# A change to a kernel

A Trainium2 kernel in raw Bass. Each change is traced through the code before it is run; then its result is given, and at the end why.

## The inputs

From the reference program:

~~~python
D_MODEL = 1024
BATCH = 1
SEQ = 256
DEPTH = 2
N_CONV_LAYERS = DEPTH // 2
N_MLA_LAYERS = DEPTH - N_CONV_LAYERS
CONV_WIDTH = 3
V_HEAD_DIM = 128
N_HEADS = D_MODEL // V_HEAD_DIM
QK_NOPE_DIM = 128
QK_ROPE_DIM = 64
KV_LORA_RANK = D_MODEL // 4
Q_LORA_RANK = 3 * D_MODEL // 8
D_FF = -(-8 * D_MODEL // (3 * 256)) * 256
ROPE_THETA = 10000.0
RMS_EPS = 1e-6
Q_BLOCK = 128
DEPTH_2 = 1
EPS = 1e-6
GRID_W = 64
D_MIX = D_MODEL
GLA_HEADS = 4
GLA_DK = 64
GLA_DV = 128
GLA_KEY_WIDTH = GLA_HEADS * GLA_DK
GLA_WIDTH = GLA_HEADS * GLA_DV
GLA_GATE_RANK = 16
GLA_GATE_NORM = 16.0
GLA_CHUNK = 64
ATT_HEADS = 8
ATT_KV_HEADS = 2
ATT_HEAD_DIM = 64
ATT_WIDTH = ATT_HEADS * ATT_HEAD_DIM
ATT_KV_WIDTH = ATT_KV_HEADS * ATT_HEAD_DIM
N_GROUPS = 8
EXPERTS_PER_GROUP = 8
N_EXPERTS = N_GROUPS * EXPERTS_PER_GROUP
TOP_K = 2
D_EXPERT = 512
MOE_BLOCK = 128
D_IN = 2336
_drawn_inputs = setup_inputs
def setup_inputs(seed=0):
    out = dict(first_inputs(seed))
    for name, value in second_inputs(seed + 1).items():
        if name != "x":
            out[name + "_2"] = value
    return out
def setup_inputs(seed=0):
    import zlib
    import numpy as np
    out = dict(_drawn_inputs(seed))
    spreads = {}
    factors = {'conv_ffn_norm_g': 3.571,
     'kv_norm_g': 6.471,
     'kv_latent_norm_g': 5.748,
     'mla_norm_g': 8.0,
     'mla_q_norm_g': 8.0,
     'mla_ffn_norm_g': 3.34,
     'gla_up_fwd_bias_2': 3.766,
     'gla_up_bwd_bias_2': 4.036,
     'gla_out_gain_2': 4.461,
     'q_norm_gain_2': 3.543,
     'k_norm_gain_2': 4.444,
     'att_out_gain_2': 4.831,
     'norm2_gain_2': 2.947,
     'b_group_2': 8.0,
     'b_expert_2': 7.219,
     'final_gain_2': 2.826}
    for name, (base, spread) in spreads.items():
        noise = np.random.default_rng([zlib.crc32(name.encode()), seed]).standard_normal(out[name].shape)
        drawn = base * np.exp(spread * noise) if base else spread * noise
        out[name] = __import__('jax').numpy.asarray(drawn.astype(out[name].dtype))
    for name, factor in factors.items():
        out[name] = (out[name] * factor).astype(out[name].dtype)
    return out
~~~

## The kernel

This version passes the check below. Parts that the changes do not touch are left out, as marked.

~~~python
import concourse.bass as bass
from concourse import mybir
import numpy as np
F32 = mybir.dt.float32
F32R = mybir.dt.float32r
I32 = mybir.dt.int32
U32 = mybir.dt.uint32
ALU = mybir.AluOpType
ACT = mybir.ActivationFunctionType
AX = mybir.AxisListType.X
P = 128
T = 256
TT = T // P
D = 1024
KD = D // P
EPS = 1e-6
DFF = 2816
JC = D // 256
JF = DFF // 256
# ... lines 20 to 32 left out
QUAD = P // CAP
BIG_NEG = -3.0e38
# ... lines 35 to 41 stand in the diff
U_CONV = 0
N_CONV = 4 * JC
U_FFN1 = U_CONV + N_CONV
N_FFN = 3 * JF
U_MLA = U_FFN1 + N_FFN
N_MLA = 14
U_FFN2 = U_MLA + N_MLA
U_WIN = U_FFN2 + N_FFN
N_WIN = 10
U_WOUT = U_WIN + N_WIN
U_MOE = U_WOUT + 4
# ... lines 53 to 55 left out
for _name, _n in (("conv_norm", 8), ("conv_w", 24), ("ffn1_norm", 8), ("kv_norm", 8), ("mla_norm", 8),
                  ("ffn2_norm", 8), ("norm1", 8), ("kv_latent", 2), ("q_norm", 3), ("att_out", 4),
                  ("up_f_bias", 2), ("up_b_bias", 2), ("gla_out", 1), ("final_norm", 8), ("norm2", 8)):
    ROWS[_name] = _at
    _at += _n
NROWS = _at
# ... lines 62 to 68 stand in the diff
NCONST = _at
N_EYE = CONST["iota"][0]
def shape_constants():
    c = np.zeros((P, NCONST), np.float32)
    def put(name, a):
        at, n = CONST[name]
        c[:, at:at + n] = a
    p = np.arange(P)
    put("ident", np.eye(P))
    put("iota", np.arange(64)[None, :] + 0 * p[:, None])
    put("before", p[:, None] < p[None, :])
    put("ones", 1.0)
    tri = np.where(p[None, :] <= p[:, None], 0.0, BIG_NEG)
    put("causal", np.concatenate([tri, np.zeros((P, P)), tri], axis=1))
# ... lines 83 to 89 stand in the diff
        row, col = (t // 64).astype(np.float32), (t % 64).astype(np.float32)
        ang = np.concatenate([row[:, None] * inv, col[:, None] * inv], axis=1).astype(np.float32)
        at = CONST["ax_cos"][0] + 32 * tt
        c[:, at:at + 32] = np.cos(ang)
        at = CONST["ax_sin"][0] + 32 * tt
        c[:, at:at + 32] = np.sin(ang)
    freq = np.float32(10000.0) ** (-np.arange(0, 64, 2, dtype=np.float32) / np.float32(64))
    put("freq", freq[None, :] + 0 * p[:, None])
    put("half", -0.5)
    return c
def program(nc, a, consts_d, out):
    sems, chained = {}, {}
    def s(name):
        name = chained.get(name, name)
        if name not in sems:
            sems[name] = nc.alloc_semaphore(name)
        return sems[name]
    stages = {}
    for kind, runs in (
# ... lines 109 to 122 left out
        base = 0
        for tag, n in runs:
            stages[f"{tag}_{kind}"] = (f"all_{kind}", base)
            base += n
    for sem, runs in (
# ... lines 128 to 130 left out
        base = 0
        for tag, n in runs:
            stages[tag], chained[tag] = (sem, base), sem
            base += n
    def mark(name, n):
        sem, base = stages.get(name, (name, 0))
        return s(sem), base + n
    def sb(name, shape, dt=F32):
# ... lines 139 to 152 stand in the diff
    assert nc.lookup_mloc(wr).addr + 4 * KD * (NG + NE) >= behind + 4 * D
# ... lines 154 to 167 stand in the diff
          for q, name in enumerate(("oT_hi", "oT_lo"))]
    def const(name):
        at, n = CONST[name]
        return cst[:, at:at + n]
    ident = const("ident")
    def col(name, i=0):
        return pcol[:, ROWS[name] + i:ROWS[name] + i + 1]
    def wk(at, n):
        assert at + n <= WORK
        return work[:, at:at + n]
    def bank(b, n=512, at=0):
        return ps[:, b, at:at + n]
    def num(u, i=None):
        return u if i is None else i * RAW + u
    def load(sp, u, unit, i=None):
        src, n = unit
        if u >= RAW:
            sp.wait_ge(s("raw_read"), num(u - RAW + 1, i))
        sp.dma_start(raw[:, u % RAW, 0:n], src).then_inc(s(f"raw_full{u % RAW}"), 16)
    def load_pair(sp, q, unit):
        if q < 2:
# ... lines 189 to 240 stand in the diff
        return pe.matmul(out_ap, stat_lo, mov_hi, start=False, stop=last, skip_group_check=True)
    def keep_busy(pe, n, b):
        for _ in range(n):
            pe.matmul(bank(b), zeros[:, :], zeros[:, None, :].broadcast_to([P, 4, P]), start=True, stop=True, skip_group_check=True)
    def by_channel(pe, u, out_bank, x, i=None, ready=None, halves=False):
        if halves:
            pe.wait_ge(s("first_lo"), 1)
        else:
            unit_ready(pe, u, i)
        hi, lo = weights(u, KD, 256)
        for f in range(2):
            for k in range(KD):
                if halves and f == 0 and k == KD // 2:
                    unit_ready(pe, u, i)
                if ready is not None and f == 0 and k % 2 == 0:
                    pe.wait_ge(*mark(ready, k // 2 + 1))
                last = passes(pe, bank(out_bank, T, f * T), hi[:, k, f * P:(f + 1) * P], lo[:, k, f * P:(f + 1) * P],
                              x[0][:, k, :], x[1][:, k, :], k == 0, k == KD - 1)
        last.then_inc(s("used"), 1)
    def by_token(pe, u, outs, x, chunks, k, c, n, first, last_unit, cols=None, i=None, between=None, ready=None, tiles=range(TT)):
        unit_ready(pe, u, i)
        hi, lo = weights(u, k, c)
        for tt in tiles:
            for part in range(len(outs[tt])):
                for q, ch in enumerate(chunks):
                    if ready is not None and tt == 0 and part == 0 and q % 2 == 0:
                        pe.wait_ge(*mark(ready, ch // 2 + 1))
                    cs = slice(part * n, part * n + n) if cols is None else cols
                    last = passes(pe, outs[tt][part], x[0][:, ch, tt * P:(tt + 1) * P], x[1][:, ch, tt * P:(tt + 1) * P],
                                  hi[:, q, cs], lo[:, q, cs], first and q == 0, last_unit and q == len(chunks) - 1)
                if between is not None and (tt, part) in ((0, 1), (1, 0)):
                    last.then_inc(s("all_acc"), 1)
                    if tt:
                        between()
# ... lines 275 to 280 stand in the diff
            pe.wait_ge(*mark(f"{prev}_h", 3))
        for tt in range(TT):
            for part in range(2):
                pe.matmul(ACC[tt][part][:, 0:P], zeros[:, :], zeros[:, :], start=True, stop=False, skip_group_check=True)
# ... lines 285 to 287 left out
        return a[name][bass.ds(q, 1)].rearrange("a p n -> p (a n)"), a[name].shape[2]
    def conv_unit(kind, j):
# ... lines 290 to 299 stand in the diff
            size[4 * j + q] = UNIT
    for u in range(U_FFN1, U_MLA):
        size[u] = UNIT
    for q, (_, n) in enumerate(mla_units):
        size[U_MLA + q] = n
    for u in range(U_FFN2, U_WIN):
        size[u] = UNIT
    for q, (_, n) in enumerate(win_units):
        size[U_WIN + q] = n
    for q in range(4):
        size[U_WOUT + q] = UNIT
    def ahead_hi(act, u):
        split_hi(act, u + SPLIT, size[u + SPLIT])
    def ahead_lo(dve, u):
        split_lo(dve, u + SPLIT, size[u + SPLIT])
    zeros = sb("zeros", [P, P], F32R)
    sel = sb("sel", [P, TT, P])
# ... lines 317 to 334 left out
        for tt in range(TT):
# ... lines 336 to 339 left out
        pool.tensor_tensor(small[:, 4 + tt:5 + tt], small[:, 2 + tt:3 + tt], const("half")[:, 0:1], ALU.pow).then_inc(s("all_rstd"), 1)
    def norm_pool(pool, tag):
        for tt in range(TT):
# ... lines 343 to 350 left out
        for tt in range(TT):
# ... lines 352 to 354 left out
        for tt in range(TT):
# ... lines 356 to 374 left out
    def add_sums(dve, units_done, prev, split=None):
        for q in range(3):
            if split is not None and q % 2 == 0:
                last = lo_half(dve, split, q // 2)
                if q:
                    last.then_inc(s("raw_read"), 1)
# ... lines 381 to 391 left out
    def both_rstd_pool(pool, tag, at=4):
        pool.wait_ge(*mark(f"{tag}_mean", 1))
        pool.tensor_tensor(small[:, at:at + 2], small[:, 2:4], const("half")[:, 0:1].broadcast_to([P, 2]), ALU.pow).then_inc(s("all_rstd"), 1)
# ... lines 395 to 397 left out
        for tt in range(TT):
# ... lines 399 to 402 left out
        for tt in range(TT):
# ... lines 404 to 410 left out
    def operand_act(act, tag, psum_tag, banks, gain, dst, first=0, at=0, also=None):
        for b, (pb, n) in enumerate(banks):
            act.wait_ge(*mark(psum_tag, at + b + 1))
            if also is not None:
                act.wait_ge(*mark(also, b + 1))
            for q in range(n):
                k = first + 2 * b + q
                last = act.activation(dst[0][:, k, :], bank(pb, T, q * T), ACT.Copy, scale=gain(2 * b + q))
            last.then_inc(s("all_hi"), 1)
    def operand_dve(dve, tag, banks, gain, dst, first=0):
        for b, (pb, n) in enumerate(banks):
            dve.wait_ge(*mark(f"{tag}_hi", b + 1))
            for q in range(n):
                k = first + 2 * b + q
                last = dve.scalar_tensor_tensor(dst[1][:, k, :], bank(pb, T, q * T), gain(2 * b + q),
                                                dst[0][:, k, :].bitcast(F32), ALU.mult, ALU.subtract)
            last.then_inc(s("all_lo"), 1)
    NORM_BANKS = [(0, 2), (1, 2), (2, 2), (3, 2)]
# ... lines 429 to 437 left out
    def parameter_columns(pe, part, b):
# ... lines 439 to 443 left out
        pe.transpose(bank(b, n), work[0:n, ROW_AT + P * part:ROW_AT + P * part + P], ident[0:n, 0:n]).then_inc(s("pcol_T"), 1)
# ... lines 445 to 481 left out
    def conv_act(act):
# ... lines 483 to 488 left out
        for j in range(JC):
            u = conv_first_unit(j)
            def a_hi():
                act.wait_ge(s("cv_y"), 2 * j + 2)
                if j >= 2:
                    act.wait_ge(s("used"), conv_out_unit(j - 2) + 1)
                act.activation(aT_hi[:, j % 2].rearrange("p f t -> p (f t)"), wk(CV + 2048, 512), ACT.Copy)\
                    .then_inc(s("cv_ahi"), 1)
# ... lines 497 to 499 left out
            act.activation(wk(CV, 512), bank(conv_bank(j, 0)), ACT.Copy).then_inc(s("cv_c"), 1)
            ahead_hi(act, u)
            ahead_hi(act, u + 1)
            if j == JC - 1:
                a_hi()
            ahead_hi(act, u + 2)
            if j < JC - 1:
                a_hi()
            if j:
# ... lines 509 to 516 stand in the diff
        dve.tensor_copy(pcol[:, 0:N_FIRST], bank(7, N_FIRST)).then_inc(s("pcol"), 1)
        first_lo(dve)
        dve.wait_ge(s("pcol"), 1)
        operand_dve(dve, "cvx", NORM_BANKS, lambda k: col("conv_norm", k), xT)
        for u in range(1, SPLIT):
            split_lo(dve, u, size[u])
        dve_step(dve, dve.memset(wk(CV + 512, 2 * ZP), 0.0))
        for j in range(JC):
# ... lines 525 to 527 left out
            w = [[col("conv_w", 8 * tap + 2 * j + f) for tap in range(3)] for f in range(2)]
# ... lines 529 to 532 left out
            def a_lo():
                dve.wait_ge(s("cv_ahi"), j + 1)
                dve.tensor_tensor(aT_lo[:, j % 2].rearrange("p f t -> p (f t)"), wk(CV + 2048, 512),
                                  aT_hi[:, j % 2].rearrange("p f t -> p (f t)").bitcast(F32), ALU.subtract)\
                    .then_inc(s("cv_alo"), 1)
# ... lines 538 to 554 left out
            if j == ROWS_AT:
# ... lines 556 to 558 left out
                gain = pcol[:, ROWS["norm1"]:ROWS["norm1"] + KD]
                dve.tensor_tensor(gain, gain, pcol[:, ROWS["final_norm"]:ROWS["final_norm"] + KD], ALU.mult).then_inc(s("norm1_gain"), 1)
            if j == JC - 1:
                a_lo()
            ahead_lo(dve, u + 2)
            if j < JC - 1:
                a_lo()
            if 0 < j < JC - 1:
                ahead_lo(dve, u + 3)
            if j == ROWS_AT:
                rope_tables_dve(dve)
    FG = 4096
    def ffn_pe(pe, n, base):
        t = f"ffn{n}"
        prev, after = (("cv", "mla"), ("mla", "n1"))[n - 1]
        other_rows(pe, prev, t)
        def up(u, parity, i=None, ready=None):
            by_channel(pe, u, 2 * parity, xT, i, ready)
            if ready is not None:
                clear_acc(pe, prev)
                rstd_rows_pe(pe, t, RB_BANK)
            by_channel(pe, u + 1, 2 * parity + 1, xT, i)
            if ready is not None:
                pe.wait_ge(s("rb"), rb_turns[t])
        def down(u, slot_j, jj, i=None, last_block=False):
            pe.wait_ge(s(f"{t}_alo"), jj)
            last = by_token(pe, u, ACC, (aT_hi[:, slot_j], aT_lo[:, slot_j]), [0, 1], 2, D, 512, False, last_block, i=i,
                            between=first_rows(pe, t, after) if last_block else None)
            last.then_inc(s("used"), 1)
        up(base, 0, ready=f"{t}x_lo")
        with pe.Fori(0, (JF - 1) // 2) as i:
            for q in range(2):
                up(base + 2 + 3 * q, (1 + q) % 2, i)
                down(base + 4 + 3 * q, q % 2, i * 2 + (1 + q), i)
        down(base + N_FFN - 1, (JF - 1) % 2, JF, last_block=True)
    def ffn_act(act, n, base, prev, gain):
        t = f"ffn{n}"
        squares_act(act, prev, t, 0)
        operand_act(act, f"{t}x", f"{t}_T", NORM_BANKS, gain, xT)
        squares_act(act, prev, t, 1)
        ahead_hi(act, base - 1)
        def gate(jj):
            act.wait_ge(s(f"{t}_g"), jj)
            act.activation(wk(FG, 512), wk(FG + 1024, 512), ACT.Silu).then_inc(s(f"{t}_silu"), 1)
        def a_hi(slot_j, jj, used, i=None):
            act.wait_ge(s(f"{t}_a"), jj)
            if used is not None:
                act.wait_ge(s("used"), num(used, i))
            act.activation(aT_hi[:, slot_j].rearrange("p f t -> p (f t)"), wk(FG + 512, 512), ACT.Copy)\
                .then_inc(s(f"{t}_ahi"), 1)
        ahead_hi(act, base)
        ahead_hi(act, base + 1)
        gate(1)
        a_hi(0, 1, None)
        with act.Fori(0, (JF - 1) // 2) as i:
            for q in range(2):
                u = base + 2 + 3 * q
                split_hi(act, u + SPLIT, UNIT, i)
                gate(i * 2 + (2 + q))
                a_hi((1 + q) % 2, i * 2 + (2 + q), u, i)
                split_hi(act, u + SPLIT + 1, UNIT, i)
                split_hi(act, u + SPLIT + 2, size[u + SPLIT + 2], i)
    def ffn_dve(dve, n, base, gain, prev):
        t = f"ffn{n}"
        add_sums(dve, base, prev, base + 1)
        operand_dve(dve, f"{t}x", NORM_BANKS, gain, xT)
        both_rstd_dve(dve, t)
        rstd_rows_dve(dve, t, 4)
        ahead_lo(dve, base - 1)
# ... lines 628 to 631 left out
        def gate(u, parity, jj0, i=None):
            dve.wait_ge(s("used"), num(u + 1, i))
            if jj0 is not None:
                dve.wait_ge(s(f"{t}_silu"), jj0)
            dve.tensor_tensor(two(wk(FG + 1024, 512)), two(bank(2 * parity)), rb2(2), ALU.mult).then_inc(s(f"{t}_g"), 1)
        def gated(u, parity, jj, jj0, i=None):
            dve.wait_ge(s("used"), num(u + 2, i))
            if jj0 is not None:
                dve.wait_ge(s(f"{t}_ahi"), jj0)
                dve.wait_ge(s(f"{t}_alo"), jj0)
            dve.tensor_tensor(two(wk(FG + 512, 512)), two(bank(2 * parity + 1)), rb2(2), ALU.mult).then_inc(s(f"{t}_u"), 1)
            dve.wait_ge(s(f"{t}_u"), jj)
            dve.wait_ge(s(f"{t}_silu"), jj)
            dve.tensor_tensor(wk(FG + 512, 512), wk(FG + 512, 512), wk(FG, 512), ALU.mult).then_inc(s(f"{t}_a"), 1)
        def a_lo(slot_j, jj):
            dve.wait_ge(s(f"{t}_ahi"), jj)
            dve.tensor_tensor(aT_lo[:, slot_j].rearrange("p f t -> p (f t)"), wk(FG + 512, 512),
                              aT_hi[:, slot_j].rearrange("p f t -> p (f t)").bitcast(F32), ALU.subtract)\
                .then_inc(s(f"{t}_alo"), 1)
        ahead_lo(dve, base)
        gate(base, 0, None)
        gated(base, 0, 1, None)
        a_lo(0, 1)
        with dve.Fori(0, (JF - 1) // 2) as i:
            for q in range(2):
                u = base + 2 + 3 * q
                split_lo(dve, u + SPLIT - 1, UNIT, i)
                gate(u, (1 + q) % 2, i * 2 + (1 + q), i)
                split_lo(dve, u + SPLIT, UNIT, i)
                gated(u, (1 + q) % 2, i * 2 + (2 + q), i * 2 + (1 + q), i)
                a_lo((1 + q) % 2, i * 2 + (2 + q))
                split_lo(dve, u + SPLIT + 1, UNIT, i)
    def rstd_dve(dve, tag, groups, at, n):
        for first, count, width in groups:
            last = dve.tensor_scalar(small[:, at + first - groups[0][0]:at + first - groups[0][0] + count],
                                     small[:, first:first + count], 1.0 / width, EPS, ALU.mult, ALU.add)
        last.then_inc(s("all_mean"), 1)
# ... lines 669 to 678 left out
    CHL = (xT_hi, xT_lo)
# ... lines 680 to 688 left out
        for tt in range(TT):
# ... lines 690 to 716 left out
    def mla_pe(pe):
        u = U_MLA
        other_rows(pe, "ffn1", "mla")
        for q in range(2):
            by_token(pe, u + q, [[bank(4, QR)], [bank(5, QR)]], xS, range(4 * q, 4 * q + 4), 4, QR, QR,
                     q == 0, q == 1, ready="mlaq_lo").then_inc(s("used"), 1)
        def latents(q):
            by_token(pe, u + 2 + q, [[bank(6, 320)], [bank(7, 320)]], xT, range(4 * q, 4 * q + 4), 4, 320, 320,
                     q == 0, q == 1, ready="mlax_lo").then_inc(s("used"), 1)
# ... lines 726 to 820 left out
        for tt in range(TT):
# ... lines 822 to 829 left out
        for half in range(2):
# ... lines 831 to 853 left out
    def mla_act(act):
# ... lines 855 to 875 left out
        def queries_read(done, first, heads, b):
            act.wait_ge(*done)
            act.activation(wk(QN + T * first, T * heads), ps[:, b:b + heads // 2, :].rearrange("p b n -> p (b n)"), ACT.Copy).then_inc(s("qn_read"), 1)
        def keys_read(q, b):
            act.wait_ge(s("keys"), q + 1)
            act.activation(wk(KN + 1024 * q, 1024), ps[:, b:b + 2, :].rearrange("p b n -> p (b n)"), ACT.Copy).then_inc(s("kn_read"), 1)
        def rotated_read(half):
            act.wait_ge(s("qpe_T"), half + 1)
            act.activation(wk(QPT + 512 * half, 512), bank(half), ACT.Copy).then_inc(s("qpt"), 1)
        def head(t):
# ... lines 886 to 894 left out
            if 1 <= t <= HEADS:
# ... lines 896 to 899 left out
                act.activation(wk(PT + 384 * (v % 2), 384), bank(2, 384), ACT.Copy).then_inc(s("pt_read"), 1)
            if t >= 2:
                v = t - 2
                act.wait_ge(s("att"), v + 1)
                act.activation(xT_hi[:, v, :], bank(3, T, T * (v % 2)), ACT.Copy).then_inc(s("at_hi"), 1)
# ... lines 905 to 908 left out
        act.activation(wk(KPT, T), bank(3, T), ACT.Copy).then_inc(s("kpt"), 1)
# ... lines 910 to 912 left out
        for half in range(2):
# ... lines 914 to 931 left out
    def mla_dve(dve):
# ... lines 933 to 941 left out
        for tt in range(TT):
# ... lines 943 to 950 left out
        for tt in range(TT):
# ... lines 952 to 956 left out
        for tt in range(TT):
# ... lines 958 to 966 left out
        def values_read(unit, q):
            dve.wait_ge(s("used"), unit + 1)
# ... lines 969 to 1019 left out
        ahead_lo(dve, u + 11)
    GROW = 9216
# ... lines 1022 to 1028 stand in the diff
        for tt in range(TT):
            dve.tensor_tensor(h[:, tt, :], h[:, tt, :], wk(GROW, D), ALU.mult).then_inc(s("gained"), 1)
# ... lines 1031 to 1035 left out
        for tt in range(TT):
            dve.tensor_scalar(h[:, tt, :], h[:, tt, :], small[:, 4 + tt:5 + tt], None, ALU.mult).then_inc(s("normed_h"), 1)
        dve.wait_ge(*mark("n1_rstd", 1))
        dve_step(dve, dve.tensor_tensor(small[:, SCALES:SCALES + 2], small[:, 24:26], small[:, 4:6], ALU.mult))
        rstd_rows_dve(dve, "n1", SCALES)
# ... lines 1041 to 1047 stand in the diff
            act.activation(wk(D * tt, D), h[:, tt, :], ACT.Square, accum_out=small[:, 6 + tt:7 + tt]).then_inc(s("all_ssq"), 1)
    def end1_pool(pool):
        both_rstd_pool(pool, "end1")
        pool.wait_ge(*mark("n1_mean", 1))
        pool.tensor_tensor(small[:, 24:26], small[:, 22:24], const("half")[:, 0:1].broadcast_to([P, 2]), ALU.pow).then_inc(s("all_rstd"), 1)
    GQ, GK, GV, SG, ZT, QK, AV = 2048, 2560, 3072, 4096, 5120, 5632, 6912
# ... lines 1054 to 1062 left out
    REF = (CH // 2 - 1, CH // 2)
    LAST = (CH - 1, 0)
# ... lines 1065 to 1075 stand in the diff
        unit_ready(pe, u + 3)
        hi, lo = weights(u + 3, KD, 160)
# ... lines 1078 to 1093 stand in the diff
        halves(8, 4, 0)
        pe.wait_ge(s("qk"), 1)
# ... lines 1096 to 1101 left out
        for tt in range(TT):
# ... lines 1103 to 1130 left out
        for odd in (1, 0):
# ... lines 1132 to 1146 left out
        for tt in range(TT):
# ... lines 1148 to 1167 left out
        for tt in range(TT):
# ... lines 1169 to 1175 left out
    def win_act(act):
# ... lines 1177 to 1181 left out
        for tt in range(TT):
# ... lines 1183 to 1202 left out
        for tt in range(TT):
# ... lines 1204 to 1209 left out
        act.activation(wk(KT, T), bank(2, T), ACT.Copy).then_inc(s("akt"), 1)
# ... lines 1211 to 1217 left out
        for tt in range(TT):
# ... lines 1219 to 1225 left out
        for at, first, n in parts:
# ... lines 1227 to 1229 left out
        for at, first, n in parts:
# ... lines 1231 to 1237 left out
    def rope_tabs_pool(pool):
        pool.wait_ge(s("rowp"), 16 * 4)
        for kind in range(2):
            even, odd = (rowp[:, 64 * kind:64 * kind + 64].rearrange("p (c e) -> p c e", e=2)[:, :, e] for e in range(2))
# ... lines 1242 to 1256 left out
        for tt in range(TT):
# ... lines 1258 to 1262 left out
        for tt in range(TT):
# ... lines 1264 to 1346 left out
    def gla_states_dve(dve):
# ... lines 1348 to 1351 left out
        for q in range(3):
            for d in range(2):
                n = q + 1 if d == 0 else 2 - q
                m = n - 1 if d == 0 else n + 1
                for r in range(2):
# ... lines 1357 to 1359 left out
                    else:
                        prev = wk(A[(5, 8)[d]] + 256 * (m - 1 if d == 0 else m) + DV * r, DV)
                        at = A[2] + 512 * d + T * r + CH * m + LAST[d]
                        last = dve.scalar_tensor_tensor(dst, prev, work[:, at:at + 1], added(d, m, r), ALU.mult, ALU.add)
# ... lines 1364 to 1366 left out
    def gla_sum_dve(dve):
        dve.wait_ge(*mark("past_read", 1))
        dve.wait_ge(*mark("own", 1))
        for tt in range(TT):
            for par in range(2):
                o = lambda v: v.rearrange("p (r q c) -> p r q c", q=2, c=DV)[:, :, par, :]
# ... lines 1373 to 1381 stand in the diff
    def gqa_pe(pe):
        def scores(t):
            c, par = slot(t)
            rows = slice(64 * par, 64 * par + 64)
            for tt in range(TT):
                last = pe.matmul(bank(t % 2, T, T * tt), xw(QT, 1024)[rows, T * c + P * tt:T * c + P * tt + P],
                                 work[rows, KT:KT + T], start=True, stop=True, skip_group_check=True)
            last.then_inc(s("ascores"), 1)
        def turned(v):
            if v:
                pe.wait_ge(s("apt_read"), v)
            for kk in range(TT):
                for tt in range(TT):
                    last = pe.transpose(bank(P_BANK, P, T * kk + P * tt), xw(PB2 + 512 * (v % 2) + T * tt + P * kk, P), ident)
# ... lines 1396 to 1461 left out
        for tt in range(TT):
# ... lines 1463 to 1465 left out
    def gqa_act(act):
        for t in range(AH + 1):
# ... lines 1468 to 1477 left out
            if t == 4:
                act.wait_ge(*mark("past", 1))
                act.activation(blk(0), ps[:, 6:8, :].rearrange("p b n -> p (b n)"), ACT.Copy).then_inc(s("past_read"), 1)
            if t >= 1:
# ... lines 1482 to 1485 left out
                act.activation(xw(PT2 + 512 * (v % 2), 512), bank(P_BANK), ACT.Copy).then_inc(s("apt_read"), 1)
            if t >= 7:
                pair_hi(act, t - 6)
            if t == 1:
                act.wait_ge(*mark("kl_T", 1))
                act.activation(blk(6), ps[:, 4:6, :].rearrange("p b n -> p (b n)"), ACT.Copy).then_inc(s("klt"), 1)
# ... lines 1492 to 1500 left out
        for tt in range(TT):
# ... lines 1502 to 1504 left out
    def gqa_dve(dve):
# ... lines 1506 to 1519 left out
        def gated(tt):
            dve.wait_ge(*mark("g_rstd", tt + 1))
            for q in range(4 * tt, 4 * tt + 4):
                last = dve.scalar_tensor_tensor(wk(OG + P * q, P), wk(OSUM + P * q, P), small[:, 80 + q:81 + q],
                                                wk(SG + P * q, P), ALU.mult, ALU.mult)
            last.then_inc(s("og"), 1)
# ... lines 1526 to 1549 left out
        for tt in range(TT):
# ... lines 1551 to 1571 left out
        for half, b in enumerate((3, 1)):
# ... lines 1573 to 1622 left out
        for tt in range(TT):
# ... lines 1624 to 1627 left out
        for tt in range(TT):
# ... lines 1629 to 1631 left out
    def router_dve(dve):
        def add_part(q):
# ... lines 1634 to 1636 left out
            else:
                dve.wait_ge(s("used"), U_MOE)
# ... lines 1639 to 1683 left out
        def gates(tt):
# ... lines 1685 to 1687 left out
            dve.tensor_tensor(at(30), at(17), at(16), ALU.subtract).then_inc(s("vdiff"), 1)
# ... lines 1689 to 1703 left out
    def by_tile(at, n=1):
# ... lines 1705 to 1713 left out
        for tt in range(TT):
            last = dve.tensor_scalar(wk(GATE + NE * tt, NE), wk(ONE + 128 * tt, NE), by_tile(36)[:, tt, :], None, ALU.mult)
        dve_step(dve, last)
        for tt in range(TT):
# ... lines 1718 to 1756 left out
    def expert_loop(eng, r, step):
        with eng.Fori(0, LOOPS) as i:
# ... lines 1759 to 1763 left out
    def slot_of(d):
        if place(d) == KEPT:
            return kept_slot[:, :, :]
# ... lines 1767 to 1779 stand in the diff
        return at.rearrange("p (s c) -> p s c", s=2)
    def landed(d):
# ... lines 1782 to 1791 left out
    def moe_sp(sp):
        def first_free(k):
            if k == 0:
                sp.wait_ge(s("raw_read"), U_WOUT)
            elif k == 2:
                sp.wait_ge(*mark("osum", 2))
            elif k in (3, 7):
                sp.wait_ge(s("used"), U_WOUT)
            elif k == 4:
                sp.wait_ge(*mark("on_T", 2))
            else:
                sp.wait_ge(s("used"), U_WOUT + 1 + (1, 5, 8, 6).index(k) if k < 9 else U_MOE)
# ... lines 1804 to 1820 left out
        def one_round(r):
# ... lines 1822 to 1845 left out
            for half, sem in ((0, landed(DOUBLES - 1)), (1, s("moe_last"))):
                sp.dma_start(slot_of(DOUBLES - 1)[:, half, :], a["moe_units"][DOUBLES - 1, :, UNIT * half:UNIT * half + UNIT]).then_inc(sem, 16)
# ... lines 1848 to 1967 left out
    def moe_act(act):
# ... lines 1969 to 1975 left out
        def gu_out(at, d, par):
            act.wait_ge(s("moe_read"), doubles_before(at, d + 2))
            act.activation(wk(GU, BLK), bank(par, BLK), ACT.Copy).then_inc(s("gu_read"), 1)
# ... lines 1979 to 1983 left out
        def y_out(at, d, par, b):
            act.wait_ge(s("moe_read"), doubles_before(at, d + 1))
            act.activation(wk(YS + BLK * par, BLK), bank(b, BLK), ACT.Copy).then_inc(s("y_out"), 1)
# ... lines 1987 to 2012 left out
        def last_out(done):
            act.wait_ge(s("moe_read"), done * DOUBLES)
            act.activation(wk(YS + BLK, BLK), bank(0, BLK), ACT.Copy).then_inc(s("y_out"), 1)
# ... lines 2016 to 2024 left out
        def column(at, e, tt, n=1):
# ... lines 2026 to 2088 left out
    def end_act(act, n):
        act.wait_ge(s("combined"), n + 1)
        for tt in range(TT):
            for part in range(2):
                if (tt, part) != (0, 0):
                    act.wait_ge(s("gained_out"), 1 if tt == 0 else 2)
                act.activation(part_of(wk(SQ[0] + D * tt, D), part), part_sums(tt, part), ACT.Square, scale=1.0 / 32,
                               accum_out=small[:, 2 * part + tt:2 * part + tt + 1]).then_inc(s("all_ssq"), 1)
        act.wait_ge(*mark("end_rstd", TT))
        act.activation(h[:, 1, HALF:D], h[:, 1, HALF:D], ACT.Copy, scale=small[:, 7:8]).then_inc(s("result_act"), 1)
# ... lines 2099 to 2101 left out
        for tt in range(TT):
            pool.wait_ge(*mark("end_mean", tt + 1))
            pool.tensor_tensor(small[:, 6 + tt:7 + tt], small[:, 4 + tt:5 + tt], const("half")[:, 0:1], ALU.pow).then_inc(s("all_rstd"), 1)
    def end_dve(dve, n):
        def gained(part):
            dve.tensor_tensor(part_of(h[:, 1, :], part), part_sums(1, part), part_of(frow[:, :], part), ALU.mult).then_inc(s("gained_out"), 1)
# ... lines 2108 to 2136 left out
    with nc.Block() as block:
        def load_rows(eng, names):
            for name, src in names:
# ... lines 2140 to 2144 left out
                eng.dma_start(work[row:row + v.shape[0], at:at + P], v).then_inc(s("first_params" if first else "params"), 16)
        @block.sync
        def _(sp):
# ... lines 2148 to 2150 left out
            sp.dma_start(raw[:, 0, 0:half], first[:, 0:half]).then_inc(s("first_half"), 16)
            sp.dma_start(raw[:, 0, half:UNIT], first[:, half:UNIT]).then_inc(s("raw_full0"), 16)
# ... lines 2153 to 2212 left out
                pool.tensor_tensor(small[:, N2 + tt:N2 + tt + 1], small[:, N2_MEAN + tt:N2_MEAN + tt + 1], const("half")[:, 0:1], ALU.pow)\
# ... lines 2214 to 2312 left out
~~~

## The check

Each version is built for the chip and then run in the instruction-level simulator with its race detector on. The run must end, and the outputs must be finite and agree with the reference within bounds. A version can fail by a data race, a semaphore race, a deadlock, NaN or inf, wrong values, a read of memory that it has not written, or a refusal by the build. The simulator fills memory that was never written with NaN and refuses most reads of bytes that still belong to an earlier tile.

## Change 1, to the kernel above

~~~diff
--- before.py
+++ after.py
@@ -35,7 +35,8 @@
 UNIT = 2048
 RAW = 6
 SPLIT = 3
-RING = RAW + 2 * SPLIT
+LINE = 16
+SPLIT_W = 2 * UNIT + LINE
 SCRATCH = 2048
 KEPT_AT = SCRATCH + 128
 RING_AT = KEPT_AT + 2 * UNIT * 4
@@ -62,7 +63,7 @@
 CONST = {}
 _at = 0
 for _name, _n in (("ident", 128), ("half", 2), ("iota", 64), ("before", 128), ("ones", 128), ("causal", 384),
-                  ("keep_f", 64), ("keep_b", 64), ("fold", 64), ("ax_cos", 64), ("ax_sin", 64),
+                  ("keep_f", 64), ("keep_b", 64), ("ax_cos", 64), ("ax_sin", 64),
                   ("freq", 32)):
     CONST[_name] = (_at, _n)
     _at += _n
@@ -83,7 +84,6 @@
     s, q = p[:, None] % 64, np.arange(64)[None, :]
     put("keep_f", s <= q)
     put("keep_b", s >= q)
-    put("fold", s == q)
     inv = np.float32(10000.0) ** (-np.arange(0, 32, 2, dtype=np.float32) / np.float32(32))
     for tt in range(TT):
         t = tt * P + p
@@ -139,14 +139,28 @@
         return nc.alloc_sbuf_tensor(name, shape, dt)
     kept_slot = sb("kept_slot", [P, 2, UNIT])
     assert nc.lookup_mloc(kept_slot).addr == KEPT_AT
-    ring = sb("ring", [P, RAW + 2 * SPLIT, UNIT])
-    raw = ring[:, 0:RAW, :]
-    w_split = nc.alloc_sbuf_tensor_at("w_split", [P, SPLIT, 2, UNIT], F32R, offset=RING_AT + RAW * UNIT * 4)
-    assert nc.lookup_mloc(ring).addr == RING_AT
-    w_pair = nc.alloc_sbuf_tensor_at("w_pair", [P, RING, UNIT], F32R, offset=RING_AT)
-    def pair_at(q):
-        return ((U_MOE + 2) % RAW, (U_MOE + 4) % RAW, RAW + 2 * (U_WOUT % SPLIT), RAW + 2 * ((U_WOUT + 1) % SPLIT))[q]
-    x_slots = sb("x_slots", [P, 4, UNIT])
+    raw = sb("raw", [P, RAW, UNIT])
+    split = sb("split", [P, SPLIT * SPLIT_W])
+    split_base = nc.lookup_mloc(split).addr
+    assert nc.lookup_mloc(raw).addr == RING_AT and split_base == RING_AT + 4 * RAW * UNIT
+    w_split = nc.alloc_sbuf_tensor_at("w_split", [P, SPLIT * SPLIT_W], F32R, offset=split_base)
+    w_raw = nc.alloc_sbuf_tensor_at("w_raw", [P, RAW, UNIT], F32R, offset=RING_AT)
+    def slot_start(v, odd):
+        line = (split_base + 4 * v * SPLIT_W) // 64 % 2
+        return v * SPLIT_W + LINE * (line != odd)
+    def part(u, half, at, n):
+        at += slot_start(u % SPLIT, still[u]) + UNIT * half
+        return w_split[:, at:at + n]
+    def whole_slot(v):
+        at = slot_start(v, 0)
+        return split[:, at:at + 2 * UNIT].rearrange("p (u n) -> p u n", u=2)
+    def pair_part(q, half):
+        if q < 2:
+            k = (U_MOE + 2 * (q + 1)) % RAW + half
+            return w_raw[:, k, :], raw[:, k, :]
+        v = (U_WOUT + q - 2) % SPLIT
+        at = slot_start(v, 0) + UNIT * half
+        return w_split[:, at:at + UNIT], split[:, at:at + UNIT]
     cst = sb("cst", [P, NCONST])
     wr = sb("wr", [P, KD, NG + NE])
     behind = -(-(nc.lookup_mloc(cst).addr + 4 * CONST["causal"][0]) // 32) * 32
@@ -154,14 +168,17 @@
     late_consts = nc.alloc_sbuf_tensor_at("late_consts", [P, D], F32, offset=behind)
     pcol = sb("pcol", [P, NROWS])
     h = sb("h", [P, TT, D])
-    at = nc.lookup_mloc(x_slots).addr
-    xT_hi, xT_lo, xS_hi, xS_lo = (nc.alloc_sbuf_tensor_at(name, [P, KD, T], F32R, offset=at + 4 * UNIT * q)
-                                  for q, name in enumerate(("xT_hi", "xT_lo", "xS_hi", "xS_lo")))
-    aT_hi = xS_hi[:, 0:4, :].rearrange("p (s f) t -> p s f t", s=2)
-    aT_lo = xS_lo[:, 0:4, :].rearrange("p (s f) t -> p s f t", s=2)
     small = sb("small", [P, 256])
     WORK = 14336
     work = sb("work", [P, WORK])
+    x_slots = sb("x_slots", [P, 4 * UNIT + LINE])
+    x_at = nc.lookup_mloc(x_slots).addr
+    xS_hi, xS_lo, xT_hi, xT_lo = (nc.alloc_sbuf_tensor_at(name, [P, KD, T], F32R, offset=x_at + 4 * UNIT * q)
+                                  for q, name in enumerate(("xS_hi", "xS_lo", "xT_hi", "xT_lo")))
+    xU_hi, xU_lo = (nc.alloc_sbuf_tensor_at(name, [P, KD, T], F32R, offset=x_at + 4 * (UNIT * q + LINE)) for q, name in ((2, "xU_hi"), (3, "xU_lo")))
+    assert x_at % 128 == 0 and nc.lookup_mloc(work).addr % 128 == 0
+    aT_hi = xS_hi[:, 0:4, :].rearrange("p (s f) t -> p s f t", s=2)
+    aT_lo = xS_lo[:, 0:4, :].rearrange("p (s f) t -> p s f t", s=2)
     ps = nc.alloc_psum_tensor("ps", [P, 8, 512], F32)
     OUT_AT = WORK - 2 * KD * T
     oT = [nc.alloc_sbuf_tensor_at(name, [P, KD, T], F32R, offset=nc.lookup_mloc(work).addr + 4 * (OUT_AT + KD * T * q))
@@ -189,52 +206,49 @@
             sp.wait_ge(s("raw_read"), U_WIN + (6, 8)[q])
         else:
             sp.wait_ge(s("used"), U_WIN + 6 + q)
-        sp.dma_start(ring[:, pair_at(q) + 1, :], unit[0]).then_inc(s(f"raw_full{(U_WOUT + q) % RAW}"), 16)
+        sp.dma_start(pair_part(q, 1)[1], unit[0]).then_inc(s(f"raw_full{(U_WOUT + q) % RAW}"), 16)
     def pair_hi(act, q):
         u = U_WOUT + q
         act.wait_ge(s(f"raw_full{u % RAW}"), 16 * (u // RAW + 1))
-        act.activation(w_pair[:, pair_at(q), :], ring[:, pair_at(q) + 1, :], ACT.Copy).then_inc(s("hi_done"), 1)
+        act.activation(pair_part(q, 0)[0], pair_part(q, 1)[1], ACT.Copy).then_inc(s("hi_done"), 1)
     def pair_lo(dve, q):
         dve.wait_ge(s("hi_done"), U_WOUT + q + 1)
-        dve.tensor_tensor(w_pair[:, pair_at(q) + 1, :], ring[:, pair_at(q) + 1, :], w_pair[:, pair_at(q), :].bitcast(F32), ALU.subtract)\
+        dve.tensor_tensor(pair_part(q, 1)[0], pair_part(q, 1)[1], pair_part(q, 0)[0].bitcast(F32), ALU.subtract)\
             .then_inc(s("raw_read"), 1)
     def split_hi(act, u, n, i=None):
         rev = u // RAW + 1
         act.wait_ge(s(f"raw_full{u % RAW}"), 16 * rev if i is None else i * 16 + 16 * rev)
         if u >= SPLIT:
             act.wait_ge(s("used"), num(u - SPLIT + 1, i))
-        act.activation(w_split[:, u % SPLIT, 0, 0:n], raw[:, u % RAW, 0:n], ACT.Copy).then_inc(s("hi_done"), 1)
+        act.activation(part(u, 0, 0, n), raw[:, u % RAW, 0:n], ACT.Copy).then_inc(s("hi_done"), 1)
     def split_lo(dve, u, n, i=None):
         dve.wait_ge(s("hi_done"), num(u + 1, i))
-        dve.tensor_tensor(w_split[:, u % SPLIT, 1, 0:n], raw[:, u % RAW, 0:n],
-                          w_split[:, u % SPLIT, 0, 0:n].bitcast(F32), ALU.subtract).then_inc(s("raw_read"), 1)
+        dve.tensor_tensor(part(u, 1, 0, n), raw[:, u % RAW, 0:n], part(u, 0, 0, n).bitcast(F32), ALU.subtract).then_inc(s("raw_read"), 1)
     def lo_half(dve, u, half):
         n = size[u] // 2
-        at = slice(n * half, n * half + n)
+        at = n * half
         dve.wait_ge(s("hi_done"), u + 1)
-        return dve.tensor_tensor(w_split[:, u % SPLIT, 1, at], raw[:, u % RAW, at], w_split[:, u % SPLIT, 0, at].bitcast(F32), ALU.subtract)
+        return dve.tensor_tensor(part(u, 1, at, n), raw[:, u % RAW, at:at + n], part(u, 0, at, n).bitcast(F32), ALU.subtract)
     def first_hi(act):
         half = UNIT // 2
         act.wait_ge(s("first_half"), 16)
-        act.activation(w_split[:, 0, 0, 0:half], raw[:, 0, 0:half], ACT.Copy).then_inc(s("first_hi"), 1)
+        act.activation(part(0, 0, 0, half), raw[:, 0, 0:half], ACT.Copy).then_inc(s("first_hi"), 1)
         act.wait_ge(s("raw_full0"), 16)
-        act.activation(w_split[:, 0, 0, half:UNIT], raw[:, 0, half:UNIT], ACT.Copy).then_inc(s("hi_done"), 1)
+        act.activation(part(0, 0, half, half), raw[:, 0, half:UNIT], ACT.Copy).then_inc(s("hi_done"), 1)
     def first_lo(dve):
         half = UNIT // 2
         dve.wait_ge(s("first_hi"), 1)
-        dve.tensor_tensor(w_split[:, 0, 1, 0:half], raw[:, 0, 0:half], w_split[:, 0, 0, 0:half].bitcast(F32), ALU.subtract)\
+        dve.tensor_tensor(part(0, 1, 0, half), raw[:, 0, 0:half], part(0, 0, 0, half).bitcast(F32), ALU.subtract)\
             .then_inc(s("first_lo"), 1)
         dve.wait_ge(s("hi_done"), 1)
-        dve.tensor_tensor(w_split[:, 0, 1, half:UNIT], raw[:, 0, half:UNIT], w_split[:, 0, 0, half:UNIT].bitcast(F32), ALU.subtract)\
+        dve.tensor_tensor(part(0, 1, half, half), raw[:, 0, half:UNIT], part(0, 0, half, half).bitcast(F32), ALU.subtract)\
             .then_inc(s("raw_read"), 1)
     def unit_ready(pe, u, i=None):
         pe.wait_ge(s("raw_read"), num(u + 1, i))
     def weights(u, k, c):
         if u >= U_WOUT:
-            return tuple(w_pair[:, pair_at(u - U_WOUT) + half, 0:k * c].rearrange("p (k c) -> p k c", k=k) for half in range(2))
-        v = u % SPLIT
-        return (w_split[:, v, 0, 0:k * c].rearrange("p (k c) -> p k c", k=k),
-                w_split[:, v, 1, 0:k * c].rearrange("p (k c) -> p k c", k=k))
+            return tuple(pair_part(u - U_WOUT, half)[0].rearrange("p (k c) -> p k c", k=k) for half in range(2))
+        return tuple(part(u, half, 0, k * c).rearrange("p (k c) -> p k c", k=k) for half in range(2))
     def passes(pe, out_ap, stat_hi, stat_lo, mov_hi, mov_lo, first, last):
         pe.matmul(out_ap, stat_hi, mov_hi, start=first, stop=False, skip_group_check=True)
         pe.matmul(out_ap, stat_hi, mov_lo, start=False, stop=False, skip_group_check=True)
@@ -275,6 +289,7 @@
         return last
     xT = (xT_hi, xT_lo)
     xS = (xS_hi, xS_lo)
+    xU = (xU_hi, xU_lo)
     ACC = [[bank(4), bank(5)], [bank(6), bank(7)]]
     def clear_acc(pe, prev=None):
         if prev is not None:
@@ -290,10 +305,19 @@
         return packed("conv_units", 4 * j + kind)
     def ffn_unit(n, kind, j):
         return packed(f"ffn{n}_units", j * 3 + kind)
+    def conv_out_unit(j):
+        return U_CONV + (4 * j + 6 if j < JC - 1 else N_CONV - 1)
     mla_units = [packed(name, q) for name, qs in (("dq_units", range(2)), ("dkv_units", range(2)), ("uq_first_units", [0]), ("uq_rope_units", [0]),
                                                   ("ukv_units", [0]), ("uq_last_units", range(2)), ("ukv_units", [1]), ("wo_units", range(4))) for q in qs]
     win_units = [packed("win_units", q) for q in range(3)] + [packed("win_gate_units", 0)] + [packed("win_units", q) for q in range(3, 9)]
     wout_units = [packed("wout_units", q) for q in range(4)]
+    still = [0] * U_MOE
+    for u in range(U_CONV, U_MLA):
+        still[u] = 1
+    for u in range(U_FFN2, U_WIN):
+        still[u] = 1
+    for q in (4, 5, 7, 8, 10, 11, 12, 13):
+        still[U_MLA + q] = 1
     size = [0] * U_MOE
     for j in range(JC):
         for q in range(4):
@@ -509,8 +533,6 @@
                 ahead_hi(act, u + 3)
             if j == ROWS_AT:
                 rope_tables_act(act)
-    def conv_out_unit(j):
-        return U_CONV + (4 * j + 6 if j < JC - 1 else N_CONV - 1)
     def conv_dve(dve):
         norm_dve(dve, "cv")
         dve.wait_ge(s("pcol_T"), 1)
@@ -1022,7 +1044,7 @@
     SCALES = 26
     def end1_dve(dve):
         add_sums(dve, U_WIN, "ffn2", U_WIN + 1)
-        operand_dve(dve, "n1x", NORM_BANKS, lambda k: col("norm1", k), xT)
+        operand_dve(dve, "n1x", NORM_BANKS, lambda k: col("norm1", k), xU)
         dve.wait_ge(s("grow"), 16)
         dve.wait_ge(*mark("end1_ssq", 2))
         dve.tensor_scalar(small[:, 2:4], small[:, 0:2], 1.0 / D, EPS, ALU.mult, ALU.add).then_inc(s("all_mean"), 1)
@@ -1041,7 +1063,7 @@
     def end1_act(act):
         squares_act(act, "ffn2", "end1", 0)
         act.wait_ge(s("norm1_gain"), 1)
-        operand_act(act, "n1x", "n1_T", NORM_BANKS, lambda k: col("norm1", k), xT)
+        operand_act(act, "n1x", "n1_T", NORM_BANKS, lambda k: col("norm1", k), xU)
         squares_act(act, "ffn2", "end1", 1)
         for tt in range(TT):
             act.wait_ge(s("gained"), tt + 1)
@@ -1065,11 +1087,11 @@
     def win_pe(pe):
         u = U_WIN
         other_rows(pe, "ffn2", "n1")
-        by_token(pe, u, [[bank(7, 256, 256 * tt)] for tt in range(TT)], xT, range(KD), KD, 256, 256, True, True, ready="n1x_lo")\
+        by_token(pe, u, [[bank(7, 256, 256 * tt)] for tt in range(TT)], xU, range(KD), KD, 256, 256, True, True, ready="n1x_lo")\
             .then_inc(s("used"), 1)
         def halves(unit, b, q):
             outs = [[bank(b + tt, 256, 256 * q)] for tt in range(TT)]
-            by_token(pe, u + unit, outs, xT, range(KD), KD, 256, 256, True, True).then_inc(s("used"), 1)
+            by_token(pe, u + unit, outs, xU, range(KD), KD, 256, 256, True, True).then_inc(s("used"), 1)
         halves(1, 4, 0)
         rstd_rows_pe(pe, "n1", 0)
         halves(2, 4, 1)
@@ -1078,16 +1100,16 @@
         for z in range(2):
             for k in range(KD):
                 last = passes(pe, bank(6, T, T * z), hi[:, k, 16 * z:16 * z + P], lo[:, k, 16 * z:16 * z + P],
-                              xT_hi[:, k, :], xT_lo[:, k, :], k == 0, k == KD - 1)
+                              xU_hi[:, k, :], xU_lo[:, k, :], k == 0, k == KD - 1)
         last.then_inc(s("used"), 1)
-        by_channel(pe, u + 4, 2, xT)
+        by_channel(pe, u + 4, 2, xU)
         pe.wait_ge(*mark("zt", 1))
         for d in range(2):
             for r in range(2):
                 last = pe.matmul(bank(d, T, T * r), up[0:16, d, P * r:P * r + P], work[0:16, ZT + T * d:ZT + T * d + T],
                                  start=True, stop=True, skip_group_check=True)
         last.then_inc(s("logits"), 1)
-        by_channel(pe, u + 5, 3, xT)
+        by_channel(pe, u + 5, 3, xU)
         pe.wait_ge(*mark("qk_read", 1))
         halves(6, 6, 0)
         halves(7, 6, 1)
@@ -1373,9 +1395,9 @@
                 last = dve.tensor_tensor(o(wk(OSUM + 512 * tt, 512)), o(bank(4 + tt)),
                                          wk(A[0] + 512 * par + 256 * tt, 256).rearrange("p (r c) -> p r c", c=DV), ALU.add)
             last.then_inc(s("osum"), 1)
-    QT, KT, PB2, PT2, OA, ON = 4096, ZT, 5120, 6144, 7168, 4096
+    QT, KT, PB2, PT2, OA, ON = 0, ZT, 1024, 2048, 3072, 0
     def xw(at, n):
-        return x_slots[:, :, :].rearrange("p s n -> p (s n)")[:, at:at + n]
+        return x_slots[:, at:at + n]
     def slot(hd):
         return hd % 4, hd // 4
     P_BANK, O_BANK, OG_BANK, ON_BANK = 2, 3, 4, 0
@@ -1767,13 +1789,13 @@
         k = place(d) - (place(d) > KEPT)
         if k in (0, 1, 5):
             at = (U_MOE + 2 * (0, 1, 5).index(k)) % RAW
-            return ring[:, at:at + 2, :]
+            return raw[:, at:at + 2, :]
         if k in (2, 9):
             return wk(0 if k == 2 else OUT_AT, 2 * UNIT).rearrange("p (u n) -> p u n", u=2)
         if k in (3, 4):
-            return x_slots[:, 2:4, :] if k == 4 else x_slots[:, 0:2, :]
-        at = RAW + 2 * ((U_WOUT + 1 + k - 6) % SPLIT)
-        return ring[:, at:at + 2, :]
+            at = 0 if k == 4 else 2 * UNIT
+            return x_slots[:, at:at + 2 * UNIT].rearrange("p (u n) -> p u n", u=2)
+        return whole_slot((U_WOUT + 1 + k - 6) % SPLIT)
     APART_LOADS = 3
     def apart_chunk(k):
         at = (wk(XT2, D), wk(XT2 + D, D), frow[:, :], late_consts[:, :])[k]
~~~

### Trace

1. The diff, hunk by hunk.
 - `RING` goes; `LINE = 16` and `SPLIT_W = 4112` arrive.
 - Constant `fold` (64 columns) is dropped, with its `put`.
 - `ring` becomes `raw` plus `split` [P, 12336], with `w_split`, `w_raw`, `slot_start`, `part`, `whole_slot`, `pair_part`.
 - `x_slots` moves behind `work` and gains 16 columns. `xS` now precedes `xT`, and aliases `xU_hi`/`xU_lo` sit 16 columns further on.
 - The split helpers and `weights` address through `part(u, ...)`, which uses `still[u]`.
 - The `xU` tuple is added, `conv_out_unit` moves up, and the `still` table is added.
 - `end1_dve`, `end1_act` and `win_pe` use `xU`.
 - `QT, PB2, PT2, OA, ON` drop by 4096, and `xw` is re-expressed.
 - `slot_of` uses `raw`, `x_slots` and `whole_slot`.

2. Space. `split` grows by 192 B and `x_slots` by 64 B. `cst` shrinks from 1186 to 1122 columns, 256 B less, so the net is 0.

3. Do the address asserts hold? `RING_AT` = 2176 + 16384 = 18560. `split_base` = 18560 + 49152 = 67712, and `cst` is at 67712 + 49344 = 117056. With 32-byte padding: `cst` 4512, `wr` 2304, `pcol` 102 columns 416 (if rows start at 0), `h` 8192, `small` 1024. Then `work` is at 133504 = 128 * 1043, and `x_at` = 190848 = 128 * 1491. The `% 128` assert holds. `behind` = 118880, `behind + 4096` = 122976, and `wr` ends at 123872, so that assert holds too. Any use of `const("fold")` would lie in left-out lines.

4. Slot geometry. 67712 / 64 = 1058 is even, and one slot is 16448 B = 257 lines. `line` is therefore 0, 1, 0 for v = 0, 1, 2. `slot_start(v, 1)` gives 16, 4112, 8240; `slot_start(v, 0)` gives 0, 4128, 8224. Each slot needs 4096 + 16 = 4112 columns, so the last ends at 12336, in bounds.

5. Can a parity change inside a slot race? For instance, a new hi half can cover 16 columns of the older lo half. `split_hi` waits `used >= u - SPLIT + 1`, the matmul reader of the older unit, which had waited for both halves through `raw_read`. The increment sits on the matmul, and the Trainium skill's PSUM page says such an engine-attached update fires on completion. `split_lo` follows through `hi_done`. This is closed.

6. `xU` against `xT`. `xU_hi` is [4112, 6160) and covers 16 columns of `xT_lo`. The new hi write waits for `n1_T`, transposes that need the final `ffn2` sums, hence follow the last `xT` matmul on PE. The Trainium skill's TensorE page says matmuls start and complete in program order. `xU_lo` ends at 8208, exactly the tensor's width.

7. The GQA buffers now fill [0, 4096): QT 0, PB2 1024, PT2 2048, OA 3072. `xU` begins at 4112, so the regions stay disjoint. `KT = ZT` lives in `work`. For the MoE, k = 3 takes [4096, 8192) after `used >= U_WOUT`, past all window matmuls; k = 4 takes [0, 4096) after `on_T`. Both match the former owners.

8. Does every producer of a split unit use the same `still` value as its reader? U_FFN1 = 16, U_MLA = 49, U_FFN2 = 63, U_WIN = 96. `still` is 1 for units 0..48 and 63..95. Within MLA it is 1 for offsets 4, 5, 7, 8, 10..13, so units 49 and 50 have 0.

9. The FFN1 loop by hand, base = 16. `ffn_act` first splits 18, 19, 20 through `ahead_hi`. The loop runs (11 - 1) // 2 = 5 trips with `u = base + 2 + 3 * q`.
 - i = 0, q = 0: static u = 18, units 21, 22, 23.
 - i = 0, q = 1: static u = 21, units 24, 25, 26.
 - i = 2, q = 1: real units 36, 37, 38.
 - i = 4, q = 1: static 24, 25, 26 plus 24 gives 48, 49, 50.
 So the last trip splits MLA units 49 and 50. `num(u, i)` moves the semaphore counts with i, but `part(u, 0, 0, n)` takes `still[25]` and `still[26]`, both 1 in Python, fixed for every trip.

10. Unit 49 (slot 1). ACT writes hi at 4112. `split_lo(dve, u + SPLIT + 1, UNIT, i)` writes lo at 6160. `mla_pe` calls `by_token(pe, u + q, ...)`, and `weights(49, 4, 384)` uses `still[49] = 0`, reading hi at 4128 and lo at 6176. Every weight comes from 16 columns too far along. Those bytes are written, so the products are finite but wrong.

11. Unit 50 (slot 2). ACT writes hi at [8240, 10288). The DVE loop stops at lo of unit 49; unit 50 matches the `add_sums(dve, base, prev, base + 1)` pattern, whose `lo_half` reads hi at `slot_start(2, 0)` = 8224. The MLA caller of that is left out, but the PE read is printed: `weights(50, 4, 384)` takes hi from 8224 too. Has anything filled [8224, 8240)? Slot 2 has held units 2, 5, ..., 47, all with `still` 1 and start 8240. Slot 1 at parity 1 ends at 4112 + 4096 = 8208; even at parity 0 it would end at 8224. `w_split` is written only through `part` so far, and `pair_part` and `whole_slot` come much later. These 16 columns are unwritten and hold NaN.

12. Consequence. `by_token` for unit 50 uses hi[:, 0, 0:16] as moving columns, so the first 16 columns of banks 4 and 5 become NaN. These are the query latents; their square sum spreads NaN to whole rows. Could an ordering or hang fault come first? The counts of `hi_done`, `raw_read` and `used` are unchanged, and the shifted reads are still behind the same waits, so none is seen.

13. The same mismatch recurs at FFN2 to window: units 96 and 97 are split with static `still[72]` and `still[73]` = 1 and read with 0. By then slot contents are older data, so it adds wrong values only.

14. Weighing. The parity mismatch at the loop's last trip is met on every schedule. Unit 49 gives finite wrong projections, but unit 50 pulls NaN fill into the query latents before any output exists. The unwritten read is the cause; since such memory is filled with NaN, not refused, the forecast is that it surfaces as NaN on the way, with the bare unwritten-read verdict second and wrong values third.

Verdict before the run: it produces NaN or inf (chance of passing: 3 in 100).

### Result

The version read memory that it had not written, or went out of bounds.

~~~text
RuntimeError: Attempt to read data for sbuf tensor w_split_49 (id: 9) accessed memory that's partially uninitialized
~~~

## Trying a fix

Steps 9 to 11 found it: the partially uninitialized `w_split` bytes fit unit 50's missing columns [8224, 8240). The message's `_49` need not name a unit. `still` must be 1 through `U_MLA + 1`, and through `U_WIN + 1` for step 13's twin, because loop addresses are static.

~~~diff
--- before.py
+++ after.py
@@ -313,7 +313,7 @@
     wout_units = [packed("wout_units", q) for q in range(4)]
     still = [0] * U_MOE
-    for u in range(U_CONV, U_MLA):
+    for u in range(U_CONV, U_MLA + SPLIT - 1):
         still[u] = 1
-    for u in range(U_FFN2, U_WIN):
+    for u in range(U_FFN2, U_WIN + SPLIT - 1):
         still[u] = 1
     for q in (4, 5, 7, 8, 10, 11, 12, 13):
~~~

Units 49, 50, 96 and 97 now have one address for the loop's split, the later `lo_half` and the matmul reads. Slots stay in bounds, and no wait or count changes. The first parity change in a slot moves to later, statically addressed units, behind the same `used` wait. The remaining risk is a second fault in the window or MoE aliases, which the early stop hid, or in left-out lines; their printed owners and waits agree. Chance of passing: 88 in 100.

The patched version passed the check.

The run confirms that one `still` value per unit, for loop and reader, ends the refused read; the patched version was not run on a chip. The patch cures the fault. Units 49, 50, 96 and 97 give up the line chosen for them; the `still` entries need not be 1 there, since with the last trip's splits written outside the `Fori` the table could have stayed (by the code). The second changed range was not tested alone. "The first parity change in a slot moves": in slot 0 it stays at unit 51.

## Why change 1 failed

A Python lookup inside a `Fori` body is made once, so each trip uses the entry of the static index, while `num(u, i)` shifts only the counts. Before the change `w_split[:, u % SPLIT, ...]` was safe, because a trip's step of 6 units leaves the slot unchanged. By the code's addresses a chip would be harmed: unit 49's weights are also read 16 columns off (not run).

The trace in hindsight. The kind of failure forecast was not right: the run stopped on the unwritten read. Steps 9 and 11 decided it. Step 14 is false in "not refused": the simulator refused the partially uninitialized read. Step 12's NaN in banks 4 and 5 was therefore not reached, and PE is unlikely to be the first reader, because `unit_ready` waits for DVE's split of unit 50; the MLA caller of that split, on which step 11 rests partly, is left out. Step 13's mismatch was not reached before the repair; the patched version removes it with the second changed range. The patched version keeps the layouts of steps 5 to 7 and passed with them.

To carry over. When a buffer address gains a per-unit table lookup inside a hardware loop, check for every trip that all writes and reads of one unit come to the same address, each access in the loop taking the table entry of its static index, above all where the last trip prefetches units of the next stage.
